# A change to a kernel

A Trainium2 kernel in raw Bass. Each change is traced through the code before it is run; then its result is given, and at the end why.

## The inputs

From the reference program:

~~~python
D_MODEL = 1024
BATCH = 1
SEQ = 256
DEPTH = 1
D_MIX = D_MODEL
ATTN_WIDTH = D_MIX // 2
HGRN_WIDTH = D_MIX - ATTN_WIDTH
ATTN_HEAD_DIM = 64
N_Q_HEADS = ATTN_WIDTH // ATTN_HEAD_DIM
N_KV_HEADS = 2
KV_WIDTH = N_KV_HEADS * ATTN_HEAD_DIM
WINDOW = 128
ATTN_BLOCK = 128
HGRN_HEAD_DIM = 128
N_HGRN_HEADS = HGRN_WIDTH // HGRN_HEAD_DIM
HGRN_CHUNK = 64
N_EXPERTS = 32
TOP_K = 4
D_EXPERT = D_MODEL
SWIGLU_LIMIT = 7.0
SWIGLU_ALPHA = 1.702
LN_EPS = 1e-5
RMS_EPS = 1e-6
DEEPNORM_ALPHA = (2.0 * DEPTH) ** 0.25
DEEPNORM_BETA = (8.0 * DEPTH) ** -0.25
IN_WIDTHS = (ATTN_WIDTH, KV_WIDTH, KV_WIDTH, HGRN_WIDTH, HGRN_WIDTH, HGRN_WIDTH, HGRN_WIDTH, HGRN_WIDTH)
IN_COLS = sum(IN_WIDTHS)
IN_SPLITS = tuple(int(c) for c in np.cumsum(IN_WIDTHS)[:-1])
kernel_name = 'hymba_swa_hgrn2_moe_encoder'
_drawn_inputs = setup_inputs
def setup_inputs(seed: int = 0) -> dict:
    key = jax.random.key(seed)
    ks = jax.random.split(key, 20)
    f32 = jnp.float32
    nrm = lambda k, shape, sc: jax.random.normal(k, shape, f32) * sc
    col_scale = jnp.concatenate([
        jnp.full((w,), sc, f32) for w, sc in zip(
            IN_WIDTHS, (1.0, 1.0, DEEPNORM_BETA, 1.0, DEEPNORM_BETA, 1.0, 1.0, 1.0))])
    return {
        'x': nrm(ks[0], (BATCH, SEQ, D_MODEL), 1.0),
        'emb_ln_g': 1.0 + nrm(ks[1], (D_MODEL,), 0.02),
        'emb_ln_b': nrm(ks[2], (D_MODEL,), 0.02),
        'w_in': nrm(ks[3], (DEPTH, D_MODEL, IN_COLS), D_MODEL ** -0.5) * col_scale,
        'attn_sink': nrm(ks[4], (DEPTH, N_Q_HEADS), 0.5),
        'hgrn_lb_logits': nrm(ks[5], (2, DEPTH + 1, HGRN_WIDTH), 0.1),
        'hgrn_norm_g': 1.0 + nrm(ks[6], (DEPTH, HGRN_WIDTH), 0.02),
        'w_out': nrm(ks[7], (DEPTH, D_MIX, D_MODEL), D_MIX ** -0.5 * DEEPNORM_BETA),
        'ln1_g': 1.0 + nrm(ks[8], (DEPTH, D_MODEL), 0.02),
        'ln1_b': nrm(ks[9], (DEPTH, D_MODEL), 0.02),
        'w_router': nrm(ks[10], (DEPTH, D_MODEL, N_EXPERTS), D_MODEL ** -0.5),
        'b_router': nrm(ks[11], (DEPTH, N_EXPERTS), 0.01),
        'w_up': nrm(ks[12], (DEPTH, N_EXPERTS, D_MODEL, 2 * D_EXPERT), D_MODEL ** -0.5),
        'b_up': nrm(ks[13], (DEPTH, N_EXPERTS, 2 * D_EXPERT), 0.01),
        'w_down': nrm(ks[14], (DEPTH, N_EXPERTS, D_EXPERT, D_MODEL), D_EXPERT ** -0.5 * DEEPNORM_BETA),
        'b_down': nrm(ks[15], (DEPTH, N_EXPERTS, D_MODEL), 0.01),
        'ln2_g': 1.0 + nrm(ks[16], (DEPTH, D_MODEL), 0.02),
        'ln2_b': nrm(ks[17], (DEPTH, D_MODEL), 0.02),
    }
def setup_inputs(seed=0):
    import zlib
    import numpy as np
    out = dict(_drawn_inputs(seed))
    spreads = {}
    factors = {'attn_sink': 4.59,
     'hgrn_norm_g': 4.64,
     'b_router': 2.935,
     'b_up': 8.0,
     'b_down': 8.0,
     'ln2_g': 2.864,
     'ln2_b': 2.874}
    for name, (base, spread) in spreads.items():
        noise = np.random.default_rng([zlib.crc32(name.encode()), seed]).standard_normal(out[name].shape)
        drawn = base * np.exp(spread * noise) if base else spread * noise
        out[name] = __import__('jax').numpy.asarray(drawn.astype(out[name].dtype))
    for name, factor in factors.items():
        out[name] = (out[name] * factor).astype(out[name].dtype)
    return out
~~~

## The kernel

This version passes the check below. Parts that the changes do not touch are left out, as marked.

~~~python
from contextlib import ExitStack
import concourse.bass as bass
from concourse import mybir
F32 = mybir.dt.float32
I32 = mybir.dt.int32
U32 = mybir.dt.uint32
ALU = mybir.AluOpType
ACT = mybir.ActivationFunctionType
AX_X = mybir.AxisListType.X
P = 128
TOPK = 4
WINDOW = 128
HG_CHUNK = 64
# ... lines 14 to 18 left out
SLOTS = 64
def counted(eng, sem):
    state = {"n": 0}
    def tick(ins):
        state["n"] += 1
        ins.then_inc(sem, 1)
    def settle():
        eng.wait_ge(sem, state["n"])
    def link(ins):
        tick(ins)
        settle()
    return link, tick, settle, state
def encoder_layer(nc, x, emb_ln_g, emb_ln_b, w_in, attn_sink, hgrn_lb_logits, hgrn_norm_g, w_out,
                  ln1_g, ln1_b, w_router, b_router, w_up, b_up, w_down, b_down, ln2_g, ln2_b, out):
    D = x.shape[2]
    KT = D // P
    TT = x.shape[1] // P
    TOK = TT * P
    NE = w_router.shape[2]
    FF = w_down.shape[2]
    HQ = attn_sink.shape[1]
    DH, NG = 64, 2
    QPG = HQ // NG
    HW = hgrn_norm_g.shape[1]
    NH = HW // P
    NC = TOK // HG_CHUNK
    NPASS = NE + TOK * TOPK // (SLOTS + 1) + 1
    NPASS += NPASS % 2
    UPC, DNC = KT, KT // 2
    CHUNKS = UPC + DNC
    CW = 2 * FF
# ... lines 50 to 53 left out
    WBUF = 3
    with ExitStack() as ctx:
        def sb(name, shape, dt=F32):
            return ctx.enter_context(nc.sbuf_tensor(name, shape, dt))
        def sem(name):
            return ctx.enter_context(nc.semaphore(name))
        bank = [ctx.enter_context(nc.psum_tensor(f"bank{i}", [P, 512], F32)) for i in range(8)]
        ring = sb("ring", [P, CHUNKS, CW])
        wbuf = sb("wbuf", [P, WBUF, 4096])
# ... lines 63 to 65 left out
        hg = [dict(k=wide(8 + d * 8), C=wide(9 + d * 8), A=wide(10 + d * 8), Dl=wide(11 + d * 8),
# ... lines 67 to 72 left out
        scanm = wide(7)
        def S(d, i):
            return state[:, d, i, :] if i < 2 else state3[:, d, :]
        bup = wbuf[:, 0, 0:2 * FF]
        ysb = wbuf[:, 0, 2048:3072]
        xT = wbuf[:, 0, 3072:3584].rearrange("p (k s) -> p k s", k=KT)
# ... lines 79 to 92 stand in the diff
        cat = catm[:, :].rearrange("p (t n) -> p t n", t=TT)
        mixa = sb("mixa", [P, 4 * NH * TOK])
        qhT = mixa[:, 0:1024]
# ... lines 96 to 102 stand in the diff
        ones = sb("ones", [P, P])
        below = sb("below", [P, P])
        maskF = sb("maskF", [P, P])
# ... lines 106 to 108 left out
        part = sb("part", [P, 1])
        epsc = sb("epsc", [P, 2])
        normg = sb("normg", [P, HW])
# ... lines 112 to 118 stand in the diff
        lbs = sb("lbs", [P, 2, NH])
        lbe = sb("lbe", [P, 2, 2, NH])
        st = sb("st", [P, TT, 2, 6])
        mv = sb("mv", [P, TT, 2])
        rstd = sb("rstd", [P, TT])
# ... lines 124 to 126 left out
        ssq = sb("ssq", [P, TT, NH])
# ... lines 128 to 138 left out
        cnt = sb("cnt", [NE, 8])
        esel = sb("esel", [P, NPASS])
        base = sb("base", [NE, NPASS])
# ... lines 142 to 151 stand in the diff
                 "actT_ready y_ready glu_ready sig_ready act_ready acc_ready stored dve_step act_step pool_step tail_step").split()
        s = {n: sem(n) for n in names}
        win_in = [sem(f"win_in{i}") for i in range(WBUF)]
        proj_read = [sem(f"proj_read{i}") for i in range(len(GROUPS))]
        job_read = [sem(f"job_read{i}") for i in range(4)]
        chunk_in = [sem(f"chunk_in{i}") for i in range(CHUNKS)]
        side_in = [sem(f"side_in{i}") for i in range(SIDE)]
        BATCH = [(t, g) for t in range(TT) for g in range(NG)]
        def two(kind, b):
            return [(kind, b, 0), (kind, b, 1)]
        STEPS = [("hT", t, i) for t in range(TT) for i in range(2)]
        STEPS += [("proj", "qa", 0), ("proj", "kv", 0), ("proj", "zf0", 0)] + two("score", 0) + two("score", 1)
        STEPS += [("proj", "zf1", 0)] + two("pT", 0) + [("pv", 0, 0)] + two("score", 2)
        STEPS += [("proj", "qh", 0)] + two("pT", 1) + [("pv", 1, 0)] + two("score", 3)
# ... lines 166 to 173 stand in the diff
        def job_is_done(eng, j):
            eng.wait_ge(s["job_done"], J[j] + 1)
        def job_is_read(eng, j):
            eng.wait_ge(job_read[J[j] % 4], J[j] // 4 + 1)
        def job_bank(j):
            return bank[J[j] % 4]
        def read(ins, j):
            ins.then_inc(job_read[J[j] % 4], 1)
# ... lines 182 to 187 left out
        up_v = w_up[0].rearrange("e (k p) n -> e k p n", p=P)
# ... lines 189 to 192 left out
        def load_chunk(sp, e, c):
            dst = ring[:, c, :]
            if c < UPC:
                src = up_v[e, c] if isinstance(e, int) else up_v[bass.ds(e, 1), c].rearrange("a p n -> (a p) n")
            else:
                dst = dst.rearrange("p (a n) -> p a n", a=2)
                src = dn_v[e, c - UPC] if isinstance(e, int) else \
                    dn_v[bass.ds(e, 1), c - UPC].rearrange("o p a n -> (o p) a n")
            sp.dma_start(dst, src).then_inc(chunk_in[c], 16)
        @block.sync
# ... lines 203 to 213 stand in the diff
                sp.wait_ge(s["proj_done"], 5 + i)
                sp.dma_start(wbuf[:, 1 + i, :].rearrange("p (k n) -> p k n", k=4),
                             w_out_v[:, 4 * i:4 * i + 4, :]).then_inc(s["wout_in"], 16)
# ... lines 217 to 242 stand in the diff
                for c in range(CHUNKS):
                    sp.wait_ge(s["chunk_used"], (p - 1) * CHUNKS + c + 1)
                    load_chunk(sp, e, c)
            for t in range(TT):
                sp.wait_ge(s["acc_ready"], t + 1)
                sp.dma_start(out_v[:, t, :], acc[:, t, :]).then_inc(s["stored"], 16)
            sp.wait_ge(s["stored"], 16 * TT)
        @block.gpsimd
        def _(pool):
            link, _, _, _ = counted(pool, s["pool_step"])
            const, _, _, _ = counted(pool, s["consts"])
# ... lines 254 to 278 left out
                   allow_small_or_imprecise_dtypes=True))
            const(g.iota(part[:, :], pattern=[[0, 1]], base=0, channel_multiplier=1,
# ... lines 281 to 288 stand in the diff
            zero(g.memset(ysb, 0.0))
        CONSTS, EPS_CONSTS, IDENT_CONSTS = 12, 2, 3
        @block.scalar
# ... lines 292 to 298 stand in the diff
            act.dma_start(br[:, :], b_router[0].partition_broadcast(P)).then_inc(s["par_in"], 16)
            def ln_std(n, t):
                act.wait_ge(s["var_ready"], 2 * n + t + 1)
                a.activation(rstd[:, t:t + 1], mv[:, t, 1:2], ACT.Sqrt, bias=epsc[:, 0:1]).then_inc(s["std_ready"], 1)
            def turned(kind, t, i):
                job_is_done(act, (kind, t, i))
                read(a.copy(hT[:, 4 * i:4 * i + 4, t * P:(t + 1) * P],
                            job_bank((kind, t, i))[:, :].rearrange("p (k n) -> p k n", k=4)), (kind, t, i))
# ... lines 307 to 314 stand in the diff
                name = f"zf{d}"
                act.wait_ge(s["proj_done"], GI[name] + 1)
                tick(a.activation(hg[d]["k"][:, 0:512], proj_bank(name, 0)[:, :], ACT.Sigmoid))
                a.activation(hg[d]["k"][:, 512:1024], proj_bank(name, 1)[:, :], ACT.Sigmoid).then_inc(proj_read[GI[name]], 1)
            def log_gate(d):
                act.wait_ge(s["logf_ready"], d + 1)
                a.activation(hg[d]["C"], hg[d]["qe"], ACT.Ln).then_inc(s["logf_in"], 1)
            def exps(d):
                act.wait_ge(s["exps_in"], 2 * d + 1)
                a.activation(hg[d]["qrel"], hg[d]["A"], ACT.Exp).then_inc(s["k_ready"], 1)
                a.activation(hg[d]["krel"], hg[d]["A"], ACT.Exp, scale=-1.0).then_inc(s["k_ready"], 1)
                act.wait_ge(s["exps_in"], 2 * d + 2)
                a.activation(hg[d]["kp"], hg[d]["Dl"], ACT.Exp).then_inc(s["k_ready"], 1)
                a.activation(hg[d]["qe"], hg[d]["C"], ACT.Exp).then_inc(s["k_ready"], 1)
            def probs(b):
                act.wait_ge(s["mx_ready"], b + 1)
                for j in range(QPG):
                    sc = score[b % 2][:, j * TOK:(j + 1) * TOK]
                    tick(a.activation(sc, sc, ACT.Exp, bias=nm[:, b % 2, j:j + 1], scale=DH ** -0.5,
                                      accum_out=den[:, b % 2, j:j + 1]))
                settle()
                a.activation(es[:, b % 2, :], es[:, b % 2, :], ACT.Exp).then_inc(s["prob_ready"], 1)
# ... lines 337 to 352 left out
            a.copy(qaT[:, 2:4, :].rearrange("p k n -> p (k n)"), proj_bank("qa", 1)[:, :]).then_inc(proj_read[GI["qa"]], 1)
# ... lines 354 to 367 left out
            a.copy(ih[:, 1, :], proj_bank("ih", 1)[:, :]).then_inc(proj_read[GI["ih"]], 1)
# ... lines 369 to 374 left out
            def cat_turned(i):
                job_is_done(act, ("catT", i, 0))
                read(a.copy(hT[:, 2 * i:2 * i + 2, :].rearrange("p k n -> p (k n)"), job_bank(("catT", i, 0))[:, :]),
                     ("catT", i, 0))
            cat_turned(0)
            cat_turned(1)
            for t in range(TT):
# ... lines 382 to 392 stand in the diff
            ln_std(1, 1)
            turned("x1T", 1, 0)
            act.wait_ge(s["top_ready"], 1)
            for t in range(TT):
                a.activation(g4[:, t, :], m8[:, t, 0:TOPK], ACT.Exp, bias=nm0[:, t:t + 1],
                             accum_out=gs[:, t:t + 1]).then_inc(s["g4_ready"], 1)
            def tokens_in(p):
                act.wait_ge(s["gath_done"], p + 1)
                a.copy(xT, bank[0][:, :].rearrange("p (k s) -> p k s", k=KT)).then_inc(s["xT_ready"], 1)
            def expert_pass(p):
                for n in range(2):
                    act.wait_ge(s["glu_ready"], 2 * p + n + 1)
                    w = slice(n * 256, n * 256 + 256)
                    a.activation(sig[:, w], glu[:, w], ACT.Sigmoid, scale=SIG_ALPHA).then_inc(s["sig_ready"], 1)
                act.wait_ge(s["put_ps"], p + 2)
                a.copy(putT[:, :], bank[2][:, 0:TOK]).then_inc(s["put_ready"], 1)
                act.wait_ge(s["actT_ps"], p + 1)
                a.copy(actT, bank[3][:, :]).then_inc(s["actT_ready"], 1)
                tokens_in(p + 1)
                act.wait_ge(s["chunk_used"], (p + 1) * CHUNKS)
# ... lines 413 to 419 stand in the diff
            npass = act.value_load(plan[0:1, NPASS:NPASS + 1], min_val=NE, max_val=NPASS - 1)
            expert_pass(0)
# ... lines 422 to 426 left out
        def _(dve):
            v = nc.vector
            link, tick, settle, vstate = counted(dve, s["dve_step"])
            def norm_stats(src, t, steps=(tick, settle, link)):
                for h in range(2):
                    steps[0](v.bn_stats(st[:, t, h, :], src[:, t, h * 512:(h + 1) * 512]))
                steps[1]()
                v.bn_aggr(mv[:, t, :], st[:, t, :, :]).then_inc(s["var_ready"], 1)
            def norm_apply(dst, n, t, params, ready, steps=(tick, settle, link)):
                dve.wait_ge(s["var_ready"], 2 * n + t + 1)
                dve.wait_ge(s[params], 32)
                steps[2](v.scalar_tensor_tensor(out=dst[:, t, :], in0=dst[:, t, :], scalar=mv[:, t, 0:1],
                                                in1=lnp[:, 0, :], op0=ALU.subtract, op1=ALU.mult))
                dve.wait_ge(s["std_ready"], 2 * n + t + 1)
                steps[2](v.reciprocal(rstd[:, t:t + 1], rstd[:, t:t + 1]))
                v.scalar_tensor_tensor(out=dst[:, t, :], in0=dst[:, t, :], scalar=rstd[:, t:t + 1],
                                       in1=lnp[:, 1, :], op0=ALU.mult, op1=ALU.add).then_inc(s[ready], 1)
            def turned(kind, t, i):
                job_is_done(dve, (kind, t, i))
                read(v.tensor_copy(hT[:, 4 * i:4 * i + 4, t * P:(t + 1) * P],
                                   job_bank((kind, t, i))[:, :].rearrange("p (k n) -> p k n", k=4)), (kind, t, i))
# ... lines 448 to 458 stand in the diff
            dve.wait_ge(s["consts"], CONSTS)
            link(v.scalar_tensor_tensor(out=dist[:, :, :], in0=dist[:, :, :], scalar=-1.0, in1=dist[:, :, :],
# ... lines 461 to 466 left out
            dve.wait_ge(s["proj_done"], GI["kv"] + 1)
            dve.wait_ge(s["zeroed"], 1)
# ... lines 469 to 471 left out
                    tick(v.tensor_copy(kpad[r, g, o, :], proj_bank("kv", 0)[r, g * TOK:(g + 1) * TOK]))
            tick(v.tensor_copy(va[:, :, :], proj_bank("kv", 1)[:, 0:TOK].rearrange("p (t n) -> p t n", t=TT)))
            settle()
            dve.sem_inc(proj_read[GI["kv"]], 1)
            def cseq(ap):
                return ap.rearrange("p (c n) -> p c n", n=HG_CHUNK)
            def gates(d):
# ... lines 479 to 484 left out
                v.tensor_scalar(B["k"], B["qe"], -1.0, 1.0, ALU.mult, ALU.add).then_inc(s["logf_ready"], 1)
            def rescaled(d):
# ... lines 487 to 490 left out
                last, ref = (HG_CHUNK - 1, HG_CHUNK // 2) if d == 0 else (0, HG_CHUNK - 1 - HG_CHUNK // 2)
                C3 = cseq(B["C"])
                shape = [P, NH * NC, HG_CHUNK]
                v.tensor_tensor(cseq(B["A"]), C3, C3[:, :, ref:ref + 1].broadcast_to(shape),
                                ALU.subtract).then_inc(s["exps_in"], 1)
                v.tensor_tensor(cseq(B["Dl"]), C3[:, :, last:last + 1].broadcast_to(shape), C3,
                                ALU.subtract).then_inc(s["exps_in"], 1)
# ... lines 498 to 503 left out
            def scaled(d):
                B = hg[d]
                dve.wait_ge(s["k_ready"], 4 * d + 4)
                last = HG_CHUNK - 1 if d == 0 else 0
# ... lines 508 to 514 left out
            def scores(b):
# ... lines 516 to 518 left out
                for h in range(2):
                    job_is_done(dve, ("score", b, h))
                    for q in range(2):
                        head = g * QPG + 2 * h + q
                        slope = 2.0 ** (-8.0 * (head + 1) / HQ)
                        ins = v.scalar_tensor_tensor(
# ... lines 525 to 537 left out
                v.tensor_scalar(nm[:, b % 2, :], mx[:, :], -1.0, None, ALU.mult).then_inc(s["mx_ready"], 1)
            def mixed(b):
                t, g = BATCH[b]
                dve.wait_ge(s["prob_ready"], b + 1)
# ... lines 542 to 549 left out
                dve.sem_inc(s["attn_cat"], 1)
                dve.sem_inc(job_read[J["pv", b, 0] % 4], 1)
# ... lines 552 to 557 left out
            def states(d, i):
# ... lines 559 to 562 left out
                else:
                    job_is_read(dve, ("kv", d, i - 1))
                    for h in range(NH):
                        w = slice(h * P, (h + 1) * P)
                        ins = v.scalar_tensor_tensor(out=S(d, i)[:, w], in0=S(d, i - 1)[:, w],
                                                     scalar=decay[:, d, h * NC + c:h * NC + c + 1], in1=ps[:, w],
                                                     op0=ALU.mult, op1=ALU.add)
# ... lines 570 to 575 stand in the diff
            scores(1)
            gates(1)
            mixed(0)
# ... lines 579 to 583 left out
            scores(3)
            scaled(1)
            mixed(2)
# ... lines 587 to 593 stand in the diff
                link(v.tensor_tensor(gz[:, t, :], gz[:, t, :], normg[:, :], ALU.mult))
            dve.sem_inc(proj_read[GI["zg"]], 1)
# ... lines 596 to 598 left out
            for t in range(TT):
                dve.wait_ge(s["rms_std"], t + 1)
                link(v.reciprocal(rr[:, t, :], rr[:, t, :]))
                for h in range(NH):
                    tick(v.scalar_tensor_tensor(
                        out=cat[:, t, HQ * DH + h * P:HQ * DH + (h + 1) * P],
                        in0=job_bank(("o", t, 0))[:, h * P:(h + 1) * P],
                        scalar=rr[:, t, h:h + 1], in1=gz[:, t, h * P:(h + 1) * P], op0=ALU.mult, op1=ALU.mult))
                settle()
# ... lines 608 to 614 stand in the diff
                link(v.max(m8[:, t, :], lg[:, t, :]))
                tick(v.max_index(i8[:, t, :], m8[:, t, :], lg[:, t, :]))
            for t in range(TT):
                for n in range(2):
                    dve.wait_ge(s["mix_done"], 2 * t + n + 1)
# ... lines 620 to 631 left out
            dve.sem_inc(s["top_ready"], 1)
# ... lines 633 to 637 left out
            v.tensor_reduce(mask[:, :, :], hot[:, 0, :, :, :].rearrange("p t j e -> p t e j"), AX_X,
                            ALU.add).then_inc(s["mask_ready"], 1)
# ... lines 640 to 643 left out
            v.tensor_scalar(key[:, :, :], key[:, :, :], -NOT_HERE, None, ALU.add).then_inc(s["key_ready"], 1)
            dve.wait_ge(s["key_ready"], 1)
            for t in range(TT):
                v.tensor_scalar(pick[:, t, :], iota_s[:, 0, :], key[:, t, 0:1], None, ALU.is_equal).then_inc(s["picked"], 1)
            v.tensor_copy(bsel[:, :], ident[:, 0:1].broadcast_to([P, SLOTS])).then_inc(s["picked"], 1)
# ... lines 649 to 655 left out
            v.tensor_reduce(gate[:, :, :], hot[:, 1, :, :, :].rearrange("p t j e -> p t e j"), AX_X,
                            ALU.add).then_inc(s["gate_ready"], 1)
# ... lines 658 to 661 left out
            v.tensor_reduce(cnt[:, 4:5], cnt[:, 1:4], AX_X, ALU.add).then_inc(s["ex_ready"], 1)
# ... lines 663 to 675 left out
            dve.sem_inc(s["sel_ready"], 1)
            for t in range(TT):
                tick(v.tensor_scalar(acc[:, t, :], X[:, t, :], DEEP_ALPHA, None, ALU.mult))
# ... lines 679 to 684 stand in the diff
            settle()
            dve.sem_inc(s["scat_read"], 1)
            done = vstate["n"]
            def scattered(p, q):
                dve.wait_ge(s["scat_done"], 4 * p + q + 1)
                w = slice((q % 2) * 512, (q % 2) * 512 + 512)
                v.tensor_tensor(acc[:, q // 2, w], acc[:, q // 2, w], bank[4 + q][:, :], ALU.add).then_inc(s["scat_read"], 1)
            def expert_pass(p, here, following):
                dve.wait_ge(s["put_ps"], p + 1)
                for t in range(TT):
                    v.tensor_scalar(gpick[:, t, :], iota_s[:, :, :].rearrange("p a n -> p (a n)"),
                                    keyp[:, t, here], gatep[:, t, here],
                                    ALU.is_equal, ALU.mult).then_inc(s["picked"], 1)
                dve.wait_ge(s["gath_done"], p + 1)
                dve.wait_ge(s["chunk_used"], p * CHUNKS + 1)
                for t in range(TT):
                    v.tensor_scalar(pick[:, t, :], iota_s[:, 0, :], keyp[:, t, following], None,
                                    ALU.is_equal).then_inc(s["picked"], 1)
                v.tensor_copy(bsel[:, :], esel[:, following].broadcast_to([P, SLOTS])).then_inc(s["picked"], 1)
                for n in range(2):
                    dve.wait_ge(s["chunk_used"], p * CHUNKS + UPC)
                    pair = bank[n][:, :].rearrange("p (f two) -> p f two", two=2)
                    w = slice(n * 256, n * 256 + 256)
                    v.tensor_scalar(glu[:, w], pair[:, :, 0], LIMIT, None, ALU.min).then_inc(s["glu_ready"], 1)
                    v.tensor_scalar(lin[:, w], pair[:, :, 1], LIMIT, -LIMIT, ALU.min, ALU.max).then_inc(s["dve_step"], 1)
                for n in range(2):
                    w = slice(n * 256, n * 256 + 256)
                    dve.wait_ge(s["dve_step"], done + 4 * p + 2 + n)
                    dve.wait_ge(s["glu_ready"], 2 * p + n + 1)
                    v.scalar_tensor_tensor(out=lin[:, w], in0=lin[:, w], scalar=1.0, in1=glu[:, w],
                                           op0=ALU.add, op1=ALU.mult).then_inc(s["dve_step"], 1)
                    dve.wait_ge(s["dve_step"], done + 4 * p + 3 + n)
                    dve.wait_ge(s["sig_ready"], 2 * p + n + 1)
                    v.tensor_tensor(act_[:, w], lin[:, w], sig[:, w], ALU.mult).then_inc(s["act_ready"], 1)
# ... lines 719 to 745 stand in the diff
                return ins
            def project(name, part_):
                g, w = GI[name], GROUPS[GI[name]][2]
# ... lines 749 to 775 left out
                ins.then_inc(s["proj_done"], 1)
            def mix_out(t, part_):
# ... lines 778 to 784 stand in the diff
                        ins = mm(bank[4 + 2 * t + n][:, :], hT[:, k, t * P:(t + 1) * P],
                                 wbuf[:, 1 + k // 4, (k % 4) * D + n * 512:(k % 4) * D + (n + 1) * 512],
# ... lines 787 to 792 stand in the diff
                for d, i in ((0, NC - 2), (1, NC - 2)):
                    job_is_read(pe, ("kv", d, i))
# ... lines 795 to 806 left out
            for step in STEPS:
# ... lines 808 to 829 left out
                if kind == "hT":
                    pe.wait_ge(s["h_ready"], d + 1)
                    ins = turn(b, X, [(d, 4 * i + k) for k in range(4)])
                elif kind == "x1T":
# ... lines 834 to 841 stand in the diff
                        pe.wait_ge(proj_read[GI["kv"]], 1)
                    t, g = BATCH[d]
# ... lines 844 to 847 left out
                elif kind == "pT":
                    pe.wait_ge(s["prob_ready"], d + 1)
# ... lines 850 to 884 left out
            pe.wait_ge(s["consts"], CONSTS)
# ... lines 886 to 891 left out
            def places():
# ... lines 893 to 897 left out
                mm(bank[7][0:NE, 1:2], below[0:NE, 0:NE], cnt[:, 4:5], start=True, stop=True).then_inc(s["route_done"], 1)
            def passes():
# ... lines 900 to 907 left out
                mm(bank[4][0:1, NPASS:NPASS + 1], cnt[:, 4:5], ones[0:NE, 0:1], start=True, stop=True).then_inc(s["plan_ps"], 1)
            def gather():
                for k in range(KT):
                    for t in range(TT):
# ... lines 912 to 921 stand in the diff
                    pe.wait_ge(side_in[c], 16)
                    return side[c]
                pe.wait_ge(chunk_in[c], 16 * p + (0 if c < SIDE else 16))
                return ring[:, c, :]
            def hidden(p):
# ... lines 927 to 931 left out
                for k in range(KT):
                    wk = weights(p, k)
                    for n in range(2):
                        for c in range(2):
                            ins = mm(bank[n][c * SLOTS:(c + 1) * SLOTS, :], xT[:, k, :],
                                     wk[:, c * FF + n * 512:c * FF + (n + 1) * 512], start=False, stop=(k == KT - 1))
# ... lines 938 to 944 stand in the diff
                pe.wait_ge(s["put_ready"], p + 1)
                scatter()
                pe.wait_ge(s["picked"], NPICK * p + TT + 1 + TT)
                for t in range(TT):
                    ins = tr(bank[2][:, t * P:(t + 1) * P], gpick[:, t, :], ident[:, :])
                ins.then_inc(s["put_ps"], 1)
                pe.wait_ge(s["act_ready"], 2 * p + 2)
                for i in range(4):
                    ins = tr(bank[3][:, i * P:(i + 1) * P], act_[:, i * P:(i + 1) * P], ident[:, :])
                ins.then_inc(s["actT_ps"], 1)
                pe.wait_ge(s["picked"], NPICK * p + 2 * TT + 2 + TT)
                gather()
# ... lines 957 to 962 stand in the diff
                            ins = mm(bank[2 + n][c * SLOTS:(c + 1) * SLOTS, :], actT[:, i * P + c * SLOTS:i * P + (c + 1) * SLOTS],
                                     wk[:, c * D + n * 512:c * D + (n + 1) * 512],
                                     start=(i == 0), stop=(i == DNC - 1))
                    ins.then_inc(s["chunk_used"], 1)
# ... lines 967 to 971 left out
            places()
            pe.sem_inc(s["put_ps"], 1)
# ... lines 974 to 985 stand in the diff
def kernel(**inputs):
    import numpy as _np
# ... lines 988 to 1003 left out
~~~

## The check

Each version is built for the chip and then run in the instruction-level simulator with its race detector on. The run must end, and the outputs must be finite and agree with the reference within bounds. A version can fail by a data race, a semaphore race, a deadlock, NaN or inf, wrong values, a read of memory that it has not written, or a refusal by the build. The simulator fills memory that was never written with NaN and refuses most reads of bytes that still belong to an earlier tile.

## Change 1, to the kernel above

~~~diff
--- before.py
+++ after.py
@@ -79,14 +79,15 @@
         actT = wbuf[:, 0, 3584:4096]
         acc = wbuf[:, 2, 0:TT * D].rearrange("p (t n) -> p t n", t=TT)
         glu, lin, sig, act_ = (wbuf[:, 2, TT * D + i * 512:TT * D + (i + 1) * 512] for i in range(4))
-        hot = wbuf[:, 1, 0:2 * TT * TOPK * NE].rearrange("p (m t j e) -> p m t j e", m=2, t=TT, j=TOPK)
-        pick = wbuf[:, 1, 512:512 + TT * SLOTS].rearrange("p (t n) -> p t n", t=TT)
-        gpick = wbuf[:, 1, 1024:1024 + TT * 2 * SLOTS].rearrange("p (t n) -> p t n", t=TT)
-        keyp, gatep = (wbuf[:, 1, o:o + TT * NPASS].rearrange("p (t n) -> p t n", t=TT) for o in (1536, 1792))
-        keyT = wbuf[0:NE, 1, 2048:2048 + TOK]
-        dlt = wbuf[0:NE, 1, 2304:2304 + 3 * NPASS].rearrange("p (i n) -> p i n", i=3)
         X = sb("X", [P, TT, D])
         hT = sb("hT", [P, KT, TOK])
+        route = hT[:, :, :].rearrange("p k n -> p (k n)")
+        hot = route[:, 0:2 * TT * TOPK * NE].rearrange("p (m t j e) -> p m t j e", m=2, t=TT, j=TOPK)
+        pick = route[:, 512:512 + TT * SLOTS].rearrange("p (t n) -> p t n", t=TT)
+        gpick = route[:, 640:640 + TT * 2 * SLOTS].rearrange("p (t n) -> p t n", t=TT)
+        keyp, gatep = (route[:, o:o + TT * NPASS].rearrange("p (t n) -> p t n", t=TT) for o in (1024, 1152))
+        keyT = route[0:NE, 1280:1280 + TOK]
+        dlt = route[0:NE, 1536:1536 + 3 * NPASS].rearrange("p (i n) -> p i n", i=3)
         lnp = sb("lnp", [P, 2, D])
         kpad = lnp[:, 0, :].rearrange("p (g o n) -> p g o n", g=NG, o=2)
         catm = sb("cat", [P, TT * D])
@@ -96,7 +97,7 @@
         ih = mixa[:, 1024:2048].rearrange("p (t n) -> p t n", t=TT)
         gz = mixa[:, 2048:3072].rearrange("p (t n) -> p t n", t=TT)
         qaT = mixa[:, 3072:4096].rearrange("p (j n) -> p j n", j=HQ // 2)
-        side = [catm[:, :], mixa[:, 0:CW], mixa[:, CW:2 * CW]]
+        side = [catm[:, :], mixa[:, 0:CW], mixa[:, CW:2 * CW], wbuf[:, 1, 0:CW], wbuf[:, 1, CW:2 * CW]]
         SIDE = len(side)
         va = sb("va", [P, TT, P])
         ident = sb("ident", [P, P])
@@ -112,7 +113,8 @@
         wr = sb("wr", [P, KT, NE])
         br = sb("br", [P, NE])
         sink = sb("sink", [P, HQ])
-        lbrow = sb("lbrow", [16, P])
+        rows = sb("rows", [32, P])
+        embT = sb("embT", [P, 2, KT])
         lbt = sb("lbt", [P, 2, 2, NH])
         lb = sb("lb", [P, 2, NH])
         oml = sb("oml", [P, 2, NH])
@@ -142,10 +144,10 @@
         plan = sb("plan", [1, NPASS + 2], I32)
         bsel = sb("bsel", [P, SLOTS])
         putT = sb("putT", [P, TOK])
-        names = ("x_in0 x_in1 emb_in ln1_in ln2_in par_in wout_in bias_in zeroed consts h_ready  "
+        names = ("x_in0 x_in1 emb_in rows_in ln1_in ln2_in par_in wout_in bias_in zeroed consts h_ready  "
                  "lb_ps proj_done job_done  logf_ready logf_in exps_in k_ready rms_sum "
                  "var_ready std_ready qh_ready qa_ready kv_ready ih_ready zg_sig gz_ready score_ready mx_ready "
-                 "prob_ready sink_ready attn_cat rec_cat sq_ready rms_in rms_std mix_done x1_ready "
+                 "prob_ready sink_ready attn_cat rec_cat sq_ready rms_in rms_std mix_half mix_done h_scaled hT_params x1_ready "
                  "logit_done top_ready g4_ready mask_ready gate_ready rank_done ex_ready route_done "
                  "key_ready sel_ready plan_ps plan_ready lbm_ready lb_exp kpT_ready aT_ready S_ready "
                  "chunk_used picked put_ps gath_done actT_ps scat_done scat_read put_ready xT_ready "
@@ -166,8 +168,8 @@
         STEPS += [("proj", "ih", 0)] + two("pT", 2) + [("pv", 2, 0)] + two("kpT", 0) + two("kpT", 1)
         STEPS += [("proj", "zg", 0)] + two("aT", 0) + two("aT", 1) + two("pT", 3) + [("pv", 3, 0)]
         STEPS += [("proj", "zg", 1)] + [("catT", 0, 0), ("catT", 1, 0), ("kv", 0, 0), ("kv", 1, 0), ("mix", 0, 0)]
-        STEPS += [("kv", 0, 1), ("kv", 1, 1), ("mix", 1, 0), ("kv", 0, 2), ("kv", 1, 2), ("o", 0, 0), ("o", 1, 0)]
-        STEPS += [("catT", 2, 0), ("catT", 3, 0), ("mix", 0, 1), ("mix", 1, 1)]
+        STEPS += [("kv", 0, 1), ("kv", 1, 1), ("kv", 0, 2), ("kv", 1, 2), ("mix", 1, 0), ("o", 0, 0), ("o", 1, 0)]
+        STEPS += [("catT", 2, 0), ("mix", 0, 1), ("catT", 3, 0), ("mix", 1, 1)]
         STEPS += two("x1T", 0) + [("logit", 0, 0)] + two("x1T", 1) + [("logit", 1, 0)]
         jobs = [x for x in STEPS if x[0] not in ("proj", "mix", "logit")]
         J = {j: n for n, j in enumerate(jobs)}
@@ -203,11 +205,12 @@
         def _(sp):
             for t in range(TT):
                 sp.dma_start(X[:, t, :], x_v[:, t, :]).then_inc(s[f"x_in{t}"], 16)
-            for i, v in enumerate((emb_ln_g, emb_ln_b)):
-                sp.dma_start(lnp[:, i, :], v.partition_broadcast(P)).then_inc(s["emb_in"], 16)
             for g, (_, c0, w) in enumerate(GROUPS):
                 if g >= WBUF:
                     sp.wait_ge(s["proj_done"], g - WBUF + 1)
+                if g == 1:
+                    for i, v in enumerate((emb_ln_g, emb_ln_b)):
+                        sp.dma_start(lnp[:, i, :], v.partition_broadcast(P)).then_inc(s["emb_in"], 16)
                 sp.dma_start(wbuf[:, g % WBUF, 0:KT * w].rearrange("p (k n) -> p k n", k=KT),
                              w_in_v[:, :, c0:c0 + w]).then_inc(win_in[g % WBUF], 16)
             for i in range(2):
@@ -217,26 +220,32 @@
             sp.wait_ge(s["attn_cat"], len(BATCH))
             sp.dma_start(lnp[:, 0, :], ln1_g[0].partition_broadcast(P)).then_inc(s["ln1_in"], 16)
             sp.dma_start(lnp[:, 1, :], ln1_b[0].partition_broadcast(P)).then_inc(s["ln1_in"], 16)
+            EARLY = (0, 1, 4, 8, 6, 10)
+            for c in EARLY:
+                load_chunk(sp, 1 if c < SIDE else 0, c)
             sp.wait_ge(s["rec_cat"], TT)
-            for c in range(SIDE, UPC):
-                load_chunk(sp, 0, c)
+            for c in range(SIDE, CHUNKS):
+                if c not in EARLY:
+                    load_chunk(sp, 0, c)
+            sp.wait_ge(s["mix_half"], TT)
+            for c in range(3, SIDE):
+                sp.dma_start(side[c], up_v[0, c]).then_inc(side_in[c], 16)
             sp.wait_ge(s["job_done"], J["catT", 3, 0] + 1)
-            for c in range(SIDE):
+            for c in range(3):
                 sp.dma_start(side[c], up_v[0, c]).then_inc(side_in[c], 16)
             sp.wait_ge(s["zeroed"], 3)
             sp.dma_start(bup[0:NE, :], b_up[0]).then_inc(s["bias_in"], 16)
             sp.dma_start(ysb[0:NE, :], b_down[0]).then_inc(s["bias_in"], 16)
-            for c in range(UPC, CHUNKS):
-                load_chunk(sp, 0, c)
             for c in range(SIDE):
-                load_chunk(sp, 1, c)
+                if c not in EARLY:
+                    load_chunk(sp, 1, c)
             sp.wait_ge(s["x1_ready"], TT)
             sp.dma_start(lnp[:, 0, :], ln2_g[0].partition_broadcast(P)).then_inc(s["ln2_in"], 16)
             sp.dma_start(lnp[:, 1, :], ln2_b[0].partition_broadcast(P)).then_inc(s["ln2_in"], 16)
             for c in range(SIDE, CHUNKS):
                 sp.wait_ge(s["chunk_used"], c + 1)
                 load_chunk(sp, 1, c)
-            sp.wait_ge(s["plan_ready"], 2)
+            sp.wait_ge(s["plan_ready"], 3)
             npass = sp.value_load(plan[0:1, NPASS:NPASS + 1], min_val=NE, max_val=NPASS - 1)
             with sp.Fori(2, npass) as p:
                 e = sp.value_load(plan[0:1, bass.ds(p, 1)], min_val=0, max_val=NE - 1)
@@ -281,8 +290,13 @@
                    allow_small_or_imprecise_dtypes=True))
             const(g.memset(esel[:, :], 0.0))
             const(g.memset(putT[:, :], 0.0))
+            job_is_done(pool, ("hT", 1, 1))
+            pool.wait_ge(s["emb_in"], 32)
+            for t in range(TT):
+                link(g.tensor_tensor(X[:, t, :], X[:, t, :], lnp[:, 0, :], ALU.mult))
+                link(g.tensor_tensor(X[:, t, :], X[:, t, :], lnp[:, 1, :], ALU.add))
+            pool.sem_inc(s["h_scaled"], 1)
             zero, _, _, _ = counted(pool, s["zeroed"])
-            pool.wait_ge(s["h_ready"], TT)
             zero(g.memset(kpad, 0.0))
             pool.wait_ge(s["proj_done"], len(GROUPS) + 1)
             zero(g.memset(bup, 0.0))
@@ -292,7 +306,9 @@
         def _(act):
             a = nc.scalar
             link, tick, settle, _ = counted(act, s["act_step"])
-            act.dma_start(lbrow[:, :], hgrn_lb_logits.rearrange("d i (h p) -> (d i h) p", p=P)).then_inc(s["par_in"], 16)
+            act.dma_start(rows[0:16, :], hgrn_lb_logits.rearrange("d i (h p) -> (d i h) p", p=P)).then_inc(s["rows_in"], 16)
+            act.dma_start(rows[16:24, :], emb_ln_g.rearrange("(k p) -> k p", p=P)).then_inc(s["rows_in"], 16)
+            act.dma_start(rows[24:32, :], emb_ln_b.rearrange("(k p) -> k p", p=P)).then_inc(s["rows_in"], 16)
             act.dma_start(sink[:, :], attn_sink[0].partition_broadcast(P)).then_inc(s["par_in"], 16)
             act.dma_start(normg[:, :], hgrn_norm_g[0].partition_broadcast(P)).then_inc(s["par_in"], 16)
             act.dma_start(wr[:, :, :], w_router[0].rearrange("(k p) n -> p k n", p=P)).then_inc(s["par_in"], 16)
@@ -307,8 +323,16 @@
             act.wait_ge(s["consts"], EPS_CONSTS)
             for t in range(TT):
                 ln_std(0, t)
-            for t, i in ((0, 0), (0, 1), (1, 0)):
-                turned("hT", t, i)
+            act.wait_ge(s["hT_params"], 1)
+            for t in range(TT):
+                job_is_done(act, ("hT", t, 0))
+                for k in range(4):
+                    ins = a.activation(hT[:, k, t * P:(t + 1) * P], job_bank(("hT", t, 0))[:, k * P:(k + 1) * P],
+                                       ACT.Identity, bias=embT[:, 1, k:k + 1], scale=embT[:, 0, k:k + 1])
+                    if k < 3:
+                        tick(ins)
+                settle()
+                read(ins, ("hT", t, 0))
             act.wait_ge(s["lbm_ready"], 1)
             a.activation(lbe[:, :, :, :], lbe[:, :, :, :], ACT.Exp).then_inc(s["lb_exp"], 1)
             def sig_gate(d):
@@ -382,11 +406,13 @@
                 job_is_done(act, ("o", t, 0))
                 for h in range(NH):
                     w = slice(h * P, (h + 1) * P)
-                    ins = a.activation(hg[t]["k"][:, w], job_bank(("o", t, 0))[:, w], ACT.Square, accum_out=ssq[:, t, h:h + 1])
+                    ins = a.activation(scanm[:, t * HW + h * P:t * HW + (h + 1) * P], job_bank(("o", t, 0))[:, w], ACT.Square, accum_out=ssq[:, t, h:h + 1])
                     tick(ins)
                 settle()
                 a.activation(rr[:, t, :], ssq[:, t, :], ACT.Sqrt, bias=epsc[:, 1:2], scale=1.0 / P).then_inc(s["rms_std"], 1)
-            cat_turned(3)
+            job_is_done(act, ("catT", 3, 0))
+            read(a.copy(hT[:, 4:8, P:2 * P], job_bank(("catT", 3, 0))[:, :].rearrange("p (k n) -> p k n", k=4)),
+                 ("catT", 3, 0))
             ln_std(1, 0)
             turned("x1T", 0, 0)
             turned("x1T", 0, 1)
@@ -413,7 +439,7 @@
                 for n in range(2):
                     a.copy(ysb[:, n * 512:(n + 1) * 512], bank[2 + n][:, :]).then_inc(s["y_ready"], 1)
             tokens_in(0)
-            act.wait_ge(s["plan_ready"], 2)
+            act.wait_ge(s["plan_ready"], 3)
             act.wait_ge(s["bias_in"], 32)
             act.sem_inc(s["put_ready"], 1)
             act.sem_inc(s["y_ready"], 2)
@@ -448,11 +474,24 @@
             for t in range(TT):
                 dve.wait_ge(s[f"x_in{t}"], 16)
                 norm_stats(X, t)
-            for t in range(TT):
-                norm_apply(X, 0, t, "emb_in", "h_ready")
-            turned("hT", 1, 1)
-            dve.wait_ge(s["lb_ps"], 1)
-            link(v.tensor_copy(lbt[:, :, :, :], bank[7][:, 0:16].rearrange("p (d i h) -> p d i h", d=2, i=2)))
+                dve.wait_ge(s["std_ready"], t + 1)
+                link(v.reciprocal(rstd[:, t:t + 1], rstd[:, t:t + 1]))
+                v.tensor_scalar(X[:, t, :], X[:, t, :], mv[:, t, 0:1], rstd[:, t:t + 1], ALU.subtract,
+                                ALU.mult).then_inc(s["h_ready"], 1)
+                if t == 0:
+                    dve.wait_ge(s["lb_ps"], 1)
+                    tick(v.tensor_copy(lbt[:, :, :, :], bank[7][:, 0:16].rearrange("p (d i h) -> p d i h", d=2, i=2)))
+                    v.tensor_copy(embT[:, :, :], bank[7][:, 16:32].rearrange("p (m k) -> p m k", m=2)).then_inc(s["hT_params"], 1)
+            dve.wait_ge(s["hT_params"], 1)
+            for t in range(TT):
+                job_is_done(dve, ("hT", t, 1))
+                for k in range(4):
+                    ins = v.tensor_scalar(hT[:, 4 + k, t * P:(t + 1) * P], job_bank(("hT", t, 1))[:, k * P:(k + 1) * P],
+                                          embT[:, 0, 4 + k:5 + k], embT[:, 1, 4 + k:5 + k], ALU.mult, ALU.add)
+                    if k < 3:
+                        tick(ins)
+                settle()
+                read(ins, ("hT", t, 1))
             link(v.tensor_tensor(lbs[:, :, :], lbt[:, :, 0, :], lbt[:, :, 1, :], ALU.max))
             v.tensor_tensor(lbe[:, :, :, :], lbt[:, :, :, :],
                             lbs[:, :, :].unsqueeze(2).broadcast_to([P, 2, 2, NH]), ALU.subtract).then_inc(s["lbm_ready"], 1)
@@ -570,6 +609,7 @@
                         if h < NH - 1:
                             tick(ins)
                 read(ins, ("kv", d, i))
+            dve.wait_ge(s["par_in"], 64)
             gates(0)
             scores(0)
             rescaled(0)
@@ -587,7 +627,6 @@
             masked(0)
             masked(1)
             mixed(3)
-            dve.wait_ge(s["par_in"], 80)
             for t in range(TT):
                 dve.wait_ge(s["zg_sig"], t + 1)
                 link(v.tensor_tensor(gz[:, t, :], gz[:, t, :], proj_bank("zg", t)[:, :], ALU.mult))
@@ -608,7 +647,9 @@
                 dve.sem_inc(s["rec_cat"], 1)
                 dve.sem_inc(job_read[J["o", t, 0] % 4], 1)
             job_is_done(dve, ("catT", 2, 0))
-            read(v.tensor_copy(hT[:, 4:6, :].rearrange("p k n -> p (k n)"), job_bank(("catT", 2, 0))[:, :]), ("catT", 2, 0))
+            read(v.tensor_copy(hT[:, 4:8, 0:P], job_bank(("catT", 2, 0))[:, :].rearrange("p (k n) -> p k n", k=4)),
+                 ("catT", 2, 0))
+            dve.wait_ge(s["h_scaled"], 1)
             def logits(t):
                 dve.wait_ge(s["logit_done"], t + 1)
                 link(v.tensor_tensor(lg[:, t, :], bank[4 + t][:, 0:NE], br[:, :], ALU.add))
@@ -679,6 +720,8 @@
             dve.wait_ge(s["plan_ps"], 1)
             v.tensor_copy(plan[0:1, 0:NPASS], bank[4][0:1, 0:NPASS]).then_inc(s["plan_ready"], 1)
             v.tensor_scalar(plan[0:1, NPASS:NPASS + 1], bank[4][0:1, NPASS:NPASS + 1], float(NE), None,
+                            ALU.add).then_inc(s["plan_ready"], 1)
+            v.tensor_scalar(plan[0:1, NPASS + 1:NPASS + 2], bank[4][0:1, NPASS:NPASS + 1], float(NE - 1), None,
                             ALU.add).then_inc(s["plan_ready"], 1)
             tick(v.tensor_copy(keyp[:, :, :], bank[6][:, 128:128 + TT * NPASS].rearrange("p (t n) -> p t n", t=TT)))
             tick(v.tensor_copy(gatep[:, :, :], bank[6][:, 256:256 + TT * NPASS].rearrange("p (t n) -> p t n", t=TT)))
@@ -719,27 +762,37 @@
                 dve.wait_ge(s["scat_read"], 4 * p + 1)
                 for q in range(4):
                     scattered(p, q)
-            dve.wait_ge(s["plan_ready"], 2)
+            dve.wait_ge(s["plan_ready"], 3)
             npass = dve.value_load(plan[0:1, NPASS:NPASS + 1], min_val=NE, max_val=NPASS - 1)
             expert_pass(0, slice(0, 1), slice(1, 2))
             with dve.Fori(1, npass) as p:
                 expert_pass(p, bass.ds(p, 1), bass.ds(p + 1, 1))
-            l3, t3, s3, _ = counted(dve, s["tail_step"])
-            dve.wait_ge(s["scat_read"], 4 * npass + 1)
+            _, t3, s3, tail = counted(dve, s["tail_step"])
+            dve.wait_ge(s["ln2_in"], 32)
             for t in range(TT):
                 for n in range(2):
-                    scattered(npass, 2 * t + n)
-                dve.wait_ge(s["scat_read"], 4 * npass + 2 * t + 3)
-                norm_stats(acc, t, (t3, s3, l3))
-            for t in range(TT):
-                norm_apply(acc, 2, t, "ln2_in", "acc_ready", (t3, s3, l3))
+                    dve.wait_ge(s["scat_done"], 4 * npass + 2 * t + n + 1)
+                    t3(v.bn_stats(st[:, t, n, :], bank[4 + 2 * t + n][:, :]))
+                s3()
+                v.bn_aggr(mv[:, t, :], st[:, t, :, :]).then_inc(s["var_ready"], 1)
+            for t in range(TT):
+                dve.wait_ge(s["var_ready"], 2 * TT + t + 1)
+                for n in range(2):
+                    w = slice(n * 512, n * 512 + 512)
+                    t3(v.scalar_tensor_tensor(out=acc[:, t, w], in0=bank[4 + 2 * t + n][:, :], scalar=mv[:, t, 0:1],
+                                              in1=lnp[:, 0, w], op0=ALU.subtract, op1=ALU.mult))
+                dve.wait_ge(s["std_ready"], 2 * TT + t + 1)
+                t3(v.reciprocal(rstd[:, t:t + 1], rstd[:, t:t + 1]))
+                s3()
+                v.scalar_tensor_tensor(out=acc[:, t, :], in0=acc[:, t, :], scalar=rstd[:, t:t + 1],
+                                       in1=lnp[:, 1, :], op0=ALU.mult, op1=ALU.add).then_inc(s["acc_ready"], 1)
         @block.tensor
         def _(pe):
             mm = nc.tensor.matmul
             tr = nc.tensor.transpose
             pe.wait_ge(s["consts"], IDENT_CONSTS)
-            pe.wait_ge(s["par_in"], 80)
-            tr(bank[7][:, 0:16], lbrow[:, :], ident[0:16, 0:16]).then_inc(s["lb_ps"], 1)
+            pe.wait_ge(s["rows_in"], 48)
+            tr(bank[7][:, 0:32], rows[:, :], ident[0:32, 0:32]).then_inc(s["lb_ps"], 1)
             def turn(b, src, tiles):
                 for n, (t, k) in enumerate(tiles):
                     ins = tr(b[:, n * P:(n + 1) * P], src[:, t, k * P:(k + 1) * P], ident[:, :])
@@ -778,7 +831,7 @@
                 if part_ == 0:
                     pe.wait_ge(proj_read[GI["zg" if t == 0 else "ih"]], 1)
                     pe.wait_ge(s["wout_in"], 32)
-                for i in (2 * part_, 2 * part_ + 1):
+                for i in ((0, 1), (2 + t,))[part_]:
                     job_is_read(pe, ("catT", i, 0))
                 for n in range(2):
                     for k in range(4 * part_, 4 * part_ + 4):
@@ -787,6 +840,8 @@
                                  start=(k == 0), stop=(k == KT - 1))
                     if part_ == 1:
                         ins.then_inc(s["mix_done"], 1)
+                if part_ == 0:
+                    ins.then_inc(s["mix_half"], 1)
             def recur(o, t):
                 for d in range(2):
                     job_is_read(pe, ("aT", d, t))
@@ -834,8 +889,12 @@
                     pe.wait_ge(s["x1_ready"], d + 1)
                     ins = turn(b, X, [(d, 4 * i + k) for k in range(4)])
                 elif kind == "catT":
-                    pe.wait_ge(*((s["attn_cat"], len(BATCH)) if d < 2 else (s["rec_cat"], TT)))
-                    ins = turn(b, cat, [(t, 2 * d + k) for k in range(2) for t in range(TT)])
+                    if d < 2:
+                        pe.wait_ge(s["attn_cat"], len(BATCH))
+                        ins = turn(b, cat, [(t, 2 * d + k) for k in range(2) for t in range(TT)])
+                    else:
+                        pe.wait_ge(s["rec_cat"], d - 1)
+                        ins = turn(b, cat, [(d - 2, 4 + k) for k in range(4)])
                 elif kind == "score":
                     if step == ("score", 0, 0):
                         pe.wait_ge(proj_read[GI["qa"]], 1)
@@ -912,10 +971,10 @@
                         ins = mm(bank[0][:, k * SLOTS:(k + 1) * SLOTS], X[:, t, k * P:(k + 1) * P], pick[:, t, :],
                                  start=(t == 0), stop=(t == TT - 1))
                 ins.then_inc(s["gath_done"], 1)
-            def scatter():
+            def scatter(start=True):
                 for q in range(4):
                     mm(bank[4 + q][:, :], putT[:, (q // 2) * P:(q // 2 + 1) * P], ysb[:, (q % 2) * 512:(q % 2 + 1) * 512],
-                       start=True, stop=True).then_inc(s["scat_done"], 1)
+                       start=start, stop=True).then_inc(s["scat_done"], 1)
             NPICK = 2 * TT + 1
             def weights(p, c):
                 if isinstance(p, int) and c < SIDE:
@@ -938,7 +997,7 @@
                     ins.then_inc(s["chunk_used"], 1)
                     if isinstance(p, int) and k == 2:
                         passes()
-            def expert_pass(p):
+            def expert_pass(p, last=False):
                 hidden(p)
                 pe.wait_ge(s["scat_read"], 4 * p + 1)
                 pe.wait_ge(s["y_ready"], 2 * p + 2)
@@ -957,6 +1016,11 @@
                 pe.wait_ge(s["actT_ready"], p + 1)
                 pe.wait_ge(s["put_ready"], p + 2)
                 for i in range(DNC):
+                    if last and i == DNC - 1:
+                        pe.wait_ge(s["scat_read"], 4 * p + 5)
+                        for q in range(4):
+                            mm(bank[4 + q][:, :], ident[:, :], acc[:, q // 2, (q % 2) * 512:(q % 2 + 1) * 512],
+                               start=True, stop=False)
                     wk = weights(p, UPC + i)
                     for n in range(2):
                         for c in range(2):
@@ -974,12 +1038,13 @@
             pe.wait_ge(s["bias_in"], 32)
             expert_pass(0)
             npass = pe.value_load(plan[0:1, NPASS:NPASS + 1], min_val=NE, max_val=NPASS - 1)
-            with pe.Fori(1, npass) as p:
+            last_pass = pe.value_load(plan[0:1, NPASS + 1:NPASS + 2], min_val=NE - 1, max_val=NPASS - 2)
+            with pe.Fori(1, last_pass) as p:
                 expert_pass(p)
-            pe.wait_ge(s["scat_read"], 4 * npass + 1)
+            expert_pass(last_pass, last=True)
             pe.wait_ge(s["y_ready"], 2 * npass + 2)
             pe.wait_ge(s["put_ready"], npass + 1)
-            scatter()
+            scatter(start=False)
 _INS = ['x', 'emb_ln_g', 'emb_ln_b', 'w_in', 'attn_sink', 'hgrn_lb_logits', 'hgrn_norm_g', 'w_out', 'ln1_g', 'ln1_b',
         'w_router', 'b_router', 'w_up', 'b_up', 'w_down', 'b_down', 'ln2_g', 'ln2_b']
 _OUTS = [((1, 256, 1024), 'float32')]
~~~

### Trace

1. Hunks in order.
- Routing scratch (`hot`, `pick`, `gpick`, `keyp`, `gatep`, `keyT`, `dlt`) moves from `wbuf` slot 1 to `hT`.
- `side` grows to 5, adding both halves of `wbuf` slot 1.
- `lbrow` becomes `rows` [32,128]; `embT` is new.
- Semaphores `rows_in`, `mix_half`, `h_scaled`, `hT_params` are added.
- STEPS: `mix(1,0)` comes after the `kv` 2 steps; `mix(0,1)` comes before `catT 3`.
- SP: embedding parameters move later; `EARLY` chunks; side loads split; `plan_ready` 3.
- Pool scales `X` in place.
- ACT and DVE apply g and b while evacuating `hT`; Square writes `scanm`.
- `catT` 2 and 3 go per token tile.
- DVE: `par_in` 64, `h_scaled`, a third plan word, and a tail that reads PSUM.
- PE: `rows` transpose, `mix_half`, a peeled last pass that puts `acc` into banks 4–7, and `scatter(start=False)`.

2. Does the scratch fit in `hT`? NPASS = 32 + 1024//65 + 1 = 48, already even. `route` has 8*256 = 2048 columns: `hot` 0–512, `pick` 512–640, `gpick` 640–896, `keyp` 1024–1120, `gatep` 1152–1248, `keyT` 1280–1536, `dlt` 1536–1680. Nothing overlaps. The last readers of `hT` are the logit matmuls. `logits(t)` begins with `dve.wait_ge(s["logit_done"], t + 1)`, and `hot` needs the indices of both tiles, so its printed use follows logit 1. Closed, the exact `hot` write line being left out.

3. Side chunks 3 and 4 overwrite slot 1, which holds w_out rows k = 0..3 (`wbuf[:, 1 + k // 4, ...]`). Part 0 reads exactly k 0..3 and its last matmul does `ins.then_inc(s["mix_half"], 1)`. SP waits for 2, so both tiles have finished with slot 1; TensorE matmuls complete in program order by the Trainium skill's TensorE page. The old scratch has left slot 1, so pass 0 reads it intact. `weights(0, c)` with c < 5 waits `side_in[c]` 16. Closed.

4. Chunk accounting. EARLY = (0,1,4,8,6,10): 0, 1, 4 load expert 1; 8, 6, 10 load expert 0. Later 5, 7, 9, 11 load expert 0 and 2, 3 load expert 1. Each ring chunk therefore gets one first load. Pass 0 waits 16 on c ≥ 5; pass 1 waits 16 on c < 5 and 32 above. That matches `16 * p + (0 if c < SIDE else 16)`. Closed.

5. Do early loads overwrite live scratch? If `wide(i)` is 1024 columns of `ring`, chunk 4 is `wide(8)`, `wide(9)`: `hg[0]` `k`, `C`; chunk 8 is the same for d = 1. SP waits `attn_cat` 4, reached in `mixed(3)`, after `scaled(1)`, `masked(0)` and `masked(1)` on DVE. ACT's reading of `C` is behind `k_ready`, which `scaled` waits for. The late Square write into `k` has moved to `scanm` (`wide(7)`, chunk 3, not early). Two tiles of 512 fit its 1024 columns, and chunk 3 is loaded only after `rec_cat` 2, which follows `rms_std`. What lives in chunks 0, 1, 6, 10 is declared in left-out lines. Nothing printed contradicts the choice.

6. Front end. Is there a cycle among DVE, PE and ACT? DVE at t = 0 waits `std_ready` 1 (ACT after `var_ready` 1), increments `h_ready`, then waits `lb_ps`. PE needs only three constants and `rows_in` 48, three ACT DMAs issued first. No cycle. The transpose gives [128,32]: columns 0–16 are the old logits, 16–32 are g then b, with element (p,k) = g[k*128+p], the value for partition p of `hT` block k.

7. Evacuation operands: ACT Identity with `scale=embT[:, 0, k:k+1]` and bias, SBUF pointer columns; DVE `tensor_scalar` with two fp32 pointers and one PSUM tensor. Both are legal. `hT_params` sits on the `embT` copy and both engines wait for it. The `lbt` tick is settled by the t = 1 `norm_stats` before `lbs` reads it. The release rides on the fourth instruction while `settle()` follows it: can PE see blocks 0..2 unfinished? The Trainium skill's PSUM page has ScalarE and VectorE queues as strict FIFO, but that alone does not state completion order. The kernel's Sigmoid pair, one tick then `then_inc(proj_read...)`, has the same dependence and passes the detector. This leaves a small residual.

8. Pool on `X`: it waits for job `("hT",1,1)`, the fourth `job_done`, so all transposes have read `X`. It waits `emb_in` 32, and each operation is linked. The memset of `kpad` over `lnp` row 0 follows the linked reads. The `ln1` DMA waits `attn_cat`, and DVE's `zeroed` wait before the kv copy puts it after Pool's last use of `lnp`. DVE waits `h_scaled` before touching `X` for the residual. Closed.

9. `par_in` fell to four DMAs, hence 64. PE no longer waits for it, though `wr` feeds the logits. DVE waits 64 before `gates(0)`, and the logit step follows `x1_ready` from DVE. PE is ordered transitively.

10. `catT`: d = 2 turns tile 0 blocks 4..7 after `rec_cat` 1, copied to `hT[:, 4:8, 0:P]`; d = 3 takes tile 1 after `rec_cat` 2. `mix(t,1)` waits catT 2+t. DVE copies catT 2 after both rec tiles, and both `o` jobs are issued before catT 2, so no cycle forms. Job order is unchanged because mix steps are not jobs.

11. Plan: the third word uses column NPASS+1 of NPASS+2, and its value npass-1 lies in 31..46. DVE increments 3, and SP, ACT, DVE wait 3. PE has no printed `plan_ready` wait. During pass 0, however, it waits for `picked` counts reached only by gpick writes that DVE issues after `dve.wait_ge(s["plan_ready"], 3)`. Closed for the new word too.

12. Last pass. PE loops 1..npass-2, then runs npass-1 with a loaded value, so the integer branches are not taken. Trip p of PE scatters, making `scat_done` 4p+4; DVE adds four, making `scat_read` 4p+5. DVE's additions need that scatter and what DVE waits for ahead of them, all of it met without the down projection, so PE's wait for 4p+5 cannot lock. Then `ident.T @ acc` writes banks 4..7 with `start=True`; the remaining down matmuls use banks 2 and 3. By the Trainium skill's PSUM page, `first_mm` clears only its own bank and quadrants, so the bits in 4..7 stay set and `scatter(start=False)` accumulates. Final `scat_done` is 4*npass+4.

13. Tail. `bn_stats` reads bank 4+2t+n after `scat_done` 4*npass+2t+n+1, q = 2t+n, matching `scatter`. Each `scalar_tensor_tensor` has one PSUM tensor, with `lnp` in SBUF. The overwrite of `acc` follows PE's ident reads, since the scatter counts come later on PE. `var_ready` 2*TT+t+1 and `std_ready` 4+t+1 continue the counts 1..4, and `s3()` settles partial products and the reciprocal before the last operation. `ln2_in` 32 is waited for.

14. Weighing. New SBUF is about 64 bytes per partition. No fault was found. The riskiest new access is the `EARLY` DMA into ring chunks still near the recurrence; for the printed `k` and `C` it closes on `sp.wait_ge(s["attn_cat"], len(BATCH))`, with `scaled` ahead of `mixed(3)`. The undeclared contents of chunks 0, 1, 6, 10 leave a data race as the main alternative. The forecast is a pass.

Verdict before the run: it passes the check (chance of passing: 83 in 100).

### Result

The version passed the check.

## Why change 1 passed

A near version failed with a data race:

~~~text
RaceCondition: Single-core race (core 0)
READ(sink) without proper synchronization with prior op WRITE(sink) that updates par_in to 16, but this READ only waited on par_in >= 0. The prior op is SDMA packets on HWDGE queue of Activation (qActDynamicHW) engines 0,1,2,3,4,5,6,7,8,9,10,11,12,13,14,15 (#3 on engine 0).
Prior Instruction I-318 : ACT DMACopy out=[dt.float32@sink_set:[[8, 128], [1, 8]]] in=[dt.float32@in_attn_sink_dram_set:[[0, 128], [1, 8]]] queue=qActDynamicHW mode=Copy oob_is_err=True cce_op=AluOpType.bypass single_packet=False ant_dge_precooked=True  update:S[par_in]+=16
[cut]
~~~

From that version to this one:

~~~diff
--- before.py
+++ after.py
@@ -610,4 +610,5 @@
                             tick(ins)
                 read(ins, ("kv", d, i))
+            dve.wait_ge(s["par_in"], 64)
             gates(0)
             scores(0)
@@ -627,5 +628,4 @@
             masked(1)
             mixed(3)
-            dve.wait_ge(s["par_in"], 64)
             for t in range(TT):
                 dve.wait_ge(s["zg_sig"], t + 1)
~~~

Parameter loading is where the near version broke. ACT issues four DMAs that increment `par_in` (`sink`, `normg`, `wr`, `br`), 4 × 16 = 64. Before the change, `pe.wait_ge(s["par_in"], 80)` stood ahead of the transpose that raises `lb_ps`, and `dve.wait_ge(s["lb_ps"], 1)` carried that order to DVE before the scores. The change makes PE wait for `rows_in` instead, so `lb_ps` no longer says anything about `sink`.

The line that replaces the cover is `dve.wait_ge(s["par_in"], 64)` ahead of `gates(0)`. In the near version the same wait stood after `mixed(3)`, behind every `scores(b)` and `mixed(b)`. Its run reports READ(sink) that "only waited on par_in >= 0", against the ACT-queue DMA that takes `par_in` to 16. The two versions differ only in where that wait stands. The part of the message that is printed does not name the reader; it is likely in the left-out lines of `scores`.

The rule, from the Trainium skill's DMA page, is that only the full completion count shows that the data has landed. Four DMAs share one semaphore, so a partial value would not identify `sink`; 64 covers all four.

On a chip. No chip run of this version is shown, and a pass in the simulator leaves that open.

The trace in hindsight. The forecast was right. No step's conclusion is false. Step 13 is loose where it says that each `scalar_tensor_tensor` has one PSUM tensor: the last one for each tile reads `acc` and `lnp`, both in SBUF, which is legal too. Step 9 decided it, noting that `par_in` "fell to four DMAs, hence 64" and that DVE waits 64 before `gates(0)`. It carried this only to `wr` and the logits, and never named `sink`, the buffer that the near version raced on; its read is in left-out lines. Step 14 ranked the `EARLY` loads as riskiest instead. Step 2 rested partly on the left-out `hot` write, and step 5 on the undeclared contents of chunks 0, 1, 6 and 10. The pass settles both doubts, and step 7's residual about the release on the fourth instruction, for the simulator only.

To carry over. When a change drops an early wait on a DMA semaphore from one engine, list every buffer those DMAs fill and check that each first reader on other engines still has a wait for the full count ahead of it, since the old wait may have reached them through another semaphore.
